# A change to a kernel

A Trainium2 kernel in Tile. Each change is traced through the code before it is run; then its result is given, and at the end why.

## The inputs

From the reference program:

~~~python
D_MODEL = 1024
BATCH = 1
SEQ = 256
DEPTH = 1
GRID_W = 64
CTX_LEN = 256
MIX_WIDTH = D_MODEL
ML_HEADS = 4
ML_WIDTH = MIX_WIDTH // 2
ML_V_DIM = ML_WIDTH // ML_HEADS
ML_QK_DIM = ML_V_DIM // 2
HG_WIDTH = MIX_WIDTH - ML_WIDTH
HG_EXPAND = 128
HG_HEADS = HG_WIDTH // HG_EXPAND
CHUNK = 64
CONV_K = 3
N_EXPERTS = 32
TOP_K = 4
D_EXPERT = D_MODEL
SWIGLU_LIMIT = 7.0
SWIGLU_ALPHA = 1.702
MOE_BLOCK = 256
EPS = 1e-6
IN_SPLITS = (2 * ML_HEADS * ML_QK_DIM, ML_WIDTH, ML_WIDTH, 4 * ML_HEADS, 2 * HG_WIDTH, HG_WIDTH, HG_WIDTH, HG_WIDTH)
IN_WIDTH = sum(IN_SPLITS)
kernel_name = 'hybrid_mlstm_hgrn2_moe_dit'
_drawn_inputs = setup_inputs
def setup_inputs(seed: int = 0) -> dict:
    key = jax.random.key(seed)
    ks = jax.random.split(key, 28)
    nrm = lambda k, shape, scale: jax.random.normal(k, shape, jnp.float32) * scale
    D = D_MODEL
    mlstm_gate_b = jnp.concatenate([
        nrm(ks[9], (DEPTH, 2, ML_HEADS), 0.1),
        jnp.linspace(3.0, 6.0, ML_HEADS) + nrm(ks[10], (DEPTH, 2, ML_HEADS), 0.1)], axis=1)
    return {
        'x': nrm(ks[0], (BATCH, SEQ, D), 1.0),
        'c': nrm(ks[1], (BATCH, D), 1.0),
        'ctx': nrm(ks[2], (BATCH, CTX_LEN, D), 1.0),
        'c_ctx': nrm(ks[3], (D,), 1.0),
        'w_ada': nrm(ks[4], (DEPTH, D, 6 * D), 0.5 * D ** -0.5),
        'b_ada': nrm(ks[5], (DEPTH, 6 * D), 0.02),
        'norm1_g': 1.0 + nrm(ks[6], (DEPTH, D), 0.02),
        'w_in': nrm(ks[7], (DEPTH, D, IN_WIDTH), D ** -0.5),
        'mlstm_conv': nrm(ks[8], (DEPTH, CONV_K, CONV_K, 2 * ML_HEADS * ML_QK_DIM), 1.0 / CONV_K),
        'mlstm_gate_b': mlstm_gate_b,
        'mlstm_norm_g': 1.0 + nrm(ks[11], (DEPTH, ML_WIDTH), 0.02),
        'hgrn_conv': nrm(ks[12], (DEPTH, CONV_K, CONV_K, 2 * HG_WIDTH), 1.0 / CONV_K),
        'hgrn_f_b': 1.0 + nrm(ks[13], (DEPTH, 2, HG_WIDTH), 0.5),
        'hgrn_lb_raw': nrm(ks[14], (DEPTH, HG_WIDTH), 0.5),
        'hgrn_norm_g': 1.0 + nrm(ks[15], (DEPTH, HG_WIDTH), 0.02),
        'w_out': nrm(ks[16], (DEPTH, MIX_WIDTH, D), MIX_WIDTH ** -0.5),
        'norm2_g': 1.0 + nrm(ks[17], (DEPTH, D), 0.02),
        'router_w': nrm(ks[18], (DEPTH, D, N_EXPERTS), D ** -0.5),
        'router_b': nrm(ks[19], (DEPTH, N_EXPERTS), 0.01),
        'w_gu': nrm(ks[20], (DEPTH, N_EXPERTS, D, 2 * D_EXPERT), D ** -0.5),
        'b_gu': nrm(ks[21], (DEPTH, N_EXPERTS, 2 * D_EXPERT), 0.02),
        'w_down': nrm(ks[22], (DEPTH, N_EXPERTS, D_EXPERT, D), D_EXPERT ** -0.5),
        'b_down': nrm(ks[23], (DEPTH, N_EXPERTS, D), 0.02),
        'final_g': 1.0 + nrm(ks[24], (D,), 0.02),
    }
def setup_inputs(seed=0):
    import zlib
    import numpy as np
    out = dict(_drawn_inputs(seed))
    spreads = {}
    factors = {'norm1_g': 5.671,
     'mlstm_norm_g': 200.0,
     'hgrn_f_b': 4.803,
     'hgrn_norm_g': 22.686,
     'router_b': 32.696,
     'b_gu': 64.0,
     'b_down': 200.0,
     'final_g': 22.297,
     'c_ctx': 4.8,
     'mlstm_conv': 2.745,
     'norm2_g': 30.024}
    for name, (base, spread) in spreads.items():
        noise = np.random.default_rng([zlib.crc32(name.encode()), seed]).standard_normal(out[name].shape)
        drawn = base * np.exp(spread * noise) if base else spread * noise
        out[name] = __import__('jax').numpy.asarray(drawn.astype(out[name].dtype))
    for name, factor in factors.items():
        out[name] = (out[name] * factor).astype(out[name].dtype)
    return out
~~~

## The kernel

This version passes the check below. Parts that the changes do not touch are left out, as marked.

~~~python
from contextlib import ExitStack
import numpy as np
import concourse.bass as bass
import concourse.tile as tile
from concourse import mybir
from concourse._compat import with_exitstack
FT = mybir.dt.float32
FR = mybir.dt.float32r
BF = mybir.dt.bfloat16
I32 = mybir.dt.int32
U8 = mybir.dt.uint8
AF = mybir.ActivationFunctionType
OP = mybir.AluOpType
AX = mybir.AxisListType
EPS = 1e-6
D = 1024
T = 256
NE = 32
CAP = 64
@with_exitstack
def tile_hybrid_backbone(
    ctx: ExitStack, tc: tile.TileContext,
# ... lines 23 to 29 stand in the diff
    act = nc.scalar.activation
    dve = nc.vector
    PSUM = bass.MemoryType.PSUM
    def dump(name, ap):
        if dbg is not None and name in dbg:
            nc.gpsimd.dma_start(dbg[name], ap)
    def bcast(src, n):
        return bass.AP(tensor=src.tensor, offset=src.offset, ap=[[0, 128], [1, n]])
    consts = ctx.enter_context(tc.tile_pool(name="consts", bufs=1))
    ring = ctx.enter_context(tc.tile_pool(name="ring", bufs=NR))
    split = ctx.enter_context(tc.tile_pool(name="split", bufs=SP))
    keep = ctx.enter_context(tc.tile_pool(name="keep", bufs=1))
    ident = consts.tile([128, 128], FT)
    jp = consts.tile([128, 128], I32)
    nc.gpsimd.iota(jp, pattern=[[1, 128]], base=0, channel_multiplier=-1)
    dve.tensor_scalar(ident, jp, 0.0, None, op0=OP.is_equal)
    ones = consts.tile([128, 128], FT)
    dve.memset(ones, 1.0)
    one_c = consts.tile([128, 1], FT)
    dve.memset(one_c, 1.0)
    fold2 = consts.tile([128, CAP], FT)
    dve.tensor_add(fold2, ident[:, :CAP], ident[:, CAP:])
    tri = consts.tile([128, 128], FT)
    dve.tensor_scalar(tri, jp, 0.0, None, op0=OP.is_gt)
# ... lines 54 to 56 left out
    sel = keep.tile([128, 2, NE], FT)
    gate = keep.tile([128, 2, NE], FT)
# ... lines 59 to 63 left out
    def evac(o, i):
        evac_i[0] += 1
        if evac_i[0] % 4:
            act(o, i, AF.Copy)
        else:
            dve.tensor_copy(o, i)
    splits = [0, None, 0, PRI]
    def halves(src):
        i = splits[0] % (SP + splits[2])
        splits[0] += 1
        p = split if i < SP else splits[1]
        wh = p.tile([128, 1024], FR, name="wh")
        wl = p.tile([128, 1024], FR, name="wl")
        with tc.high_priority(min(splits[3], tc.cur_priority)):
            act(wh, src, AF.Copy)
            dve.tensor_sub(wl, src, wh.bitcast(FT))
        return wh, wl
    def rsqrt(o, ssq, n, pool):
        v, w, t = [pool.tile(list(o.shape), FT, name=f"rs{i}", bufs=2) for i in range(3)]
        dve.tensor_scalar(v, ssq, 1.0 / n, EPS, op0=OP.mult, op1=OP.add)
        dve.tensor_scalar(t.bitcast(I32), v.bitcast(I32), 1, None, op0=OP.logical_shift_right)
        dve.tensor_scalar(w, v, -0.5, None, op0=OP.mult)
        dve.tensor_scalar(o.bitcast(I32), t.bitcast(I32), -1.0, float(0x5F3759DF), op0=OP.mult, op1=OP.add)
        for _ in range(3):
            if o.shape[-1] == 1 and len(o.shape) == 2:
                dve.scalar_tensor_tensor(t, o, w, o, op0=OP.mult, op1=OP.mult)
# ... lines 90 to 92 left out
            dve.scalar_tensor_tensor(o, t, 1.5, o, op0=OP.add, op1=OP.mult)
    rings = [None, 0]
    loaded = [0]
    def load_rows(w, r0, nr, c0, ncol):
        i = loaded[0] % (NR + rings[1])
        loaded[0] += 1
        t = (ring if i < NR else rings[0]).tile([128, 2048], FT, name="w")
        v = t.rearrange("p (a f) -> p a f", a=nr)
        nc.sync.dma_start(v, w[r0:r0 + 128 * nr, c0:c0 + ncol].rearrange("(a p) f -> p a f", p=128))
        return v
    front = ExitStack()
# ... lines 104 to 110 stand in the diff
    aacc = [fo.tile([128, D], FT, name=f"aacc{i}") for i in range(3)]
    hss = fo.tile([128, 2, 8], FT, name="hss")
    hr = fo.tile([128, 2, 8], FT, name="hr")
# ... lines 114 to 124 stand in the diff
    hl = ph.tile([128, 8, 512], FR, name="hl")
    front_x = ExitStack()
    px = front_x.enter_context(tc.tile_pool(name="px", bufs=1, side="right"))
    stc = fc.tile([16, 128], FT, name="stc")
    nc.scalar.dma_start(stc[0:8], c[0].rearrange("(b p) -> b p", p=128))
    nc.scalar.dma_start(stc[8:16], c_ctx.rearrange("(b p) -> b p", p=128))
    xin = px.tile([128, 4, D], FT, name="xin")
    wa = [load_rows(w_ada[0], 0, 2, 0, D)]
    nc.sync.dma_start(xin[:, 2:4], x[0].rearrange("(a p) d -> p a d", p=128))
    wa.append(load_rows(w_ada[0], 256, 2, 0, D))
# ... lines 135 to 140 left out
    col = {}
    def stage(name, src, j=0):
        nonlocal r
        n = src.shape[0]
        nc.gpsimd.dma_start(st[r:r + n, j, :], src)
        col[name] = r
        r += n
    stage("ba", b_ada[0, 0:2048].rearrange("(b p) -> b p", p=128))
    stage("g1n", norm1_g[0].rearrange("(b p) -> b p", p=128))
    stage("fb", hg_f_b[0].rearrange("a (b p) -> (a b) p", p=128))
    stage("lb", hg_lb[0].rearrange("(b p) -> b p", p=128))
# ... lines 152 to 157 stand in the diff
        nc.gpsimd.dma_start(gb[32 * g:32 * g + 4, :], ml_gate_b[0, g].rearrange("(h o) -> h o", o=1))
    ptr = bank()
    nc.tensor.transpose(ptr[:, 0:16], stc, ident[0:16, 0:16])
    silc = fc.tile([128, 16], FT, name="silc")
    act(silc, ptr[:, 0:16], AF.Sigmoid)
    dve.tensor_mul(silc, silc, ptr[:, 0:16])
    silr = fc.tile([128, 8, 4], FR, name="silr")
    silv = silc.rearrange("p (w k) -> p k w", w=2)
# ... lines 166 to 168 left out
    dve.tensor_add(fold4, ident[0:4, 0:2], ident[0:4, 2:4])
    ss = fc.tile([128, 4], FT, name="ss")
    r1 = fc.tile([128, 4], FT, name="r1")
    hT = px.tile([128, 8, 512], FT, name="hT")
    for g in (1, 0):
        for a in (2 * g, 2 * g + 1):
            act(hT[:, 2 * a:2 * a + 2].rearrange("p k t -> p (k t)"), xin[:, a], AF.Square, accum_out=ss[:, a:a + 1])
        rsqrt(r1[:, 2 * g:2 * g + 2], ss[:, 2 * g:2 * g + 2], D, fc)
# ... lines 177 to 183 stand in the diff
    ptr = bank()
    nc.tensor.transpose(ptr[:, 0:128], st[:, 0, :], ident)
    nc.tensor.transpose(ptr[:, 128:256], st[:, 1, :], ident)
    cols = fc.tile([128, 256], FT, name="cols")
    dve.tensor_copy(cols, ptr[:, :256])
    hc0 = 128 + col["hc"]
    wgh = px.tile([128, 8, 128], FR, name="wgh")
    wgl = px.tile([128, 8, 128], FR, name="wgl")
# ... lines 192 to 198 left out
    pa = [pj.tile([128, 512], FT, name="pj") for _ in range(4)]
    for g in range(2):
        for q in range(4):
            w = wa.pop(0) if wa else load_rows(w_ada[0], 256 * q, 2, g * D, D)
            for i in range(2):
                k = 2 * q + i
                wh, wl = halves(w[:, i])
                for n in range(2):
                    s = slice(n * 512, (n + 1) * 512)
                    mm(pa[2 * g + n][0:4, :], silr[:, k], wh[:, s], start=(k == 0), stop=False)
                    mm(pa[2 * g + n][0:4, :], silr[:, k], wl[:, s], start=False, stop=(k == 7))
    arow = px.tile([4, 2048], FT, name="arow")
    for n in range(4):
        (act(arow[:, n * 512:(n + 1) * 512], pa[n][0:4, :], AF.Copy) if n % 2 else
# ... lines 213 to 225 left out
    def proj_cols(c0, t0s, parts=None):
        ps = [pj.tile([128, 512], FT, name="pj") for _ in t0s]
        w = None if parts else load_rows(w_in[0], 0, 8, c0, 256)
        for i in range(2):
            wh, wl = parts[i] if parts else halves(w[:, 4 * i:4 * i + 4, :].rearrange("p a f -> p (a f)"))
# ... lines 231 to 239 left out
    def proj_tok(c0, tiles):
        ps = [pj.tile([128, 512], FT, name="pj") for _ in range(len(tiles) // 2)]
        w = load_rows(w_in[0], 0, 8, c0, 256)
        for i in range(2):
            wh, wl = halves(w[:, 4 * i:4 * i + 4, :].rearrange("p a f -> p (a f)"))
# ... lines 245 to 254 left out
    def conv_silu(ps, t0, taps, dst=None, scale=1.0):
# ... lines 256 to 259 left out
        pl = pre[:, 256:].rearrange("p (r c) -> p r c", c=64)
        al = ac[:, 256:].rearrange("p (r c) -> p r c", c=64)
        for i in range(3):
            for j in range(3):
# ... lines 264 to 266 left out
                co, ci, m = max(0, 1 - j), max(0, j - 1), 64 - abs(j - 1)
# ... lines 268 to 273 left out
        dst = ac[:, t0:] if dst is None else dst
# ... lines 275 to 277 left out
    for k in range(8):
# ... lines 279 to 282 left out
        last_hl = dve.tensor_sub(hl[:, k], hm, hh[:, k].bitcast(FT))
# ... lines 284 to 286 left out
    lbc = cols[:, col["lb"]:col["lb"] + 4]
    dve.tensor_sub(lbw, lbc, lbc)
    act(lbw, lbw, AF.Exp)
    dve.reciprocal(lb1, lbw)
    dve.tensor_mul(lbw, lbw, lb1)
    dve.tensor_sub(lb0, lbw, lbw)
    dve.tensor_scalar(lb1, lb0, -1.0, 1.0, op0=OP.mult, op1=OP.add)
# ... lines 294 to 303 left out
    for k in range(8):
        mm(pg, wgh[:, k], hh[:, k], start=(k == 0), stop=False)
        mm(pg, wgh[:, k], hl[:, k], start=False, stop=False)
        mm(pg, wgl[:, k], hh[:, k], start=False, stop=(k == 7))
    front_x.close()
    def rev(ap):
        return ap.rearrange("p (a t) -> p a t", a=2)[:, :, ::-1]
    fs = ExitStack()
    cp = fs.enter_context(tc.tile_pool(name="cp", bufs=1, reuse_waits="tile"))
    fw = fs.enter_context(tc.tile_pool(name="fw", bufs=2, reuse_waits="tile"))
    nc.gpsimd.memset(mv[:, :, :, 128:130], 1.0)
# ... lines 315 to 321 stand in the diff
    M_, mT = MM[0:R, 0, 0:256], MM[0:R, 1, 0:256]
    nc.gpsimd.memset(ig, 0.0)
    nc.gpsimd.memset(fg, 0.0)
    act(ig[0:4], pg[0:4], AF.Identity, bias=gb[0:4])
    act(ig[32:36].rearrange("p (a t) -> p a t", a=2), rev(pg[32:36]), AF.Identity, bias=gb[32:36])
    act(fg[0:4], pg[64:68], AF.Identity, bias=gb[64:68])
    act(fg[32:36].rearrange("p (a t) -> p a t", a=2), rev(pg[96:100]), AF.Identity, bias=gb[96:100])
    dump("ig", ig)
    dump("fg", fg)
    act(t0_, fg, AF.Abs)
    act(t0_, t0_, AF.Exp, scale=-1.0)
    act(t0_, t0_, AF.Ln, bias=one_c[:R])
    dve.scalar_tensor_tensor(fg, fg, 0.0, t0_, op0=OP.min, op1=OP.subtract)
# ... lines 335 to 337 left out
    dve.tensor_tensor_scan(F_, blk, fg, 0.0, op0=OP.mult, op1=OP.add)
    dve.tensor_sub(u_, ig, F_)
    umax = fc.tile([R, 4], FT, name="umax")
    dve.tensor_reduce(umax, u_.rearrange("p (b t) -> p b t", b=4), axis=AX.X, op=OP.max)
    gtot = fc.tile([R, 4], FT, name="gtot")
    dve.tensor_copy(gtot, F_[:, 127:512:128])
    mst = fc.tile([R, 4], FT, name="mst")
    dve.memset(mst, 0.0)
    for b in range(3):
        dve.scalar_tensor_tensor(mst[:, b + 1:b + 2], mst[:, b:b + 1], umax[:, b:b + 1], gtot[:, b:b + 1],
                                 op0=OP.max, op1=OP.add)
    for i in range(2):
        s = slice(256 + 128 * i, 384 + 128 * i)
        dve.tensor_tensor_scan(M_[:, 128 * i:128 * (i + 1)], u_[:, s], u_[:, s], mst[:, 2 + i:3 + i],
                               op0=OP.max, op1=OP.max)
    gs = fc.tile([R, 8], FT, name="gs")
# ... lines 354 to 356 left out
    dve.tensor_scalar(gs[:, 3:6], gs[:, 0:3], gtot[:, 2:3], None, op0=OP.add)
# ... lines 358 to 360 left out
    for a, b, sg in ((0, 4, 1), (32, 36, -1)):
        dve.tensor_tensor(BB[a:b, 0:3], u3[a:b, 0:3, ::sg], gs[a:b, 0:3].unsqueeze(2).to_broadcast([4, 3, 128]), op=OP.add)
        dve.tensor_tensor(BB[a:b, 3:7], u3[a:b, 0:4, ::sg], gs[a:b, 3:7].unsqueeze(2).to_broadcast([4, 4, 128]), op=OP.add)
    nc.gpsimd.memset(NM, 0.0)
    dve.tensor_add(mT, M_, F_[:, 256:])
    dve.tensor_scalar(NM[0:4], M_[0:4], -1.0, None, op0=OP.mult)
    dve.tensor_scalar(NM[32:36], M_[32:36, ::-1], -1.0, None, op0=OP.mult)
    dve.tensor_copy(BB[0:4, 7:9].rearrange("p a t -> p (a t)"), mT[0:4])
    dve.tensor_copy(BB[32:36, 7:9].rearrange("p a t -> p (a t)"), mT[32:36, ::-1])
    pbb = bank()
    for i in range(9):
        nc.tensor.transpose(pbb[:, i * R:(i + 1) * R], BB[:, i, :], ident[0:R, 0:R])
    dve.tensor_copy(bcol[:, 0:7], pbb[:, 0:7 * R].rearrange("p (i r) -> p i r", r=R))
# ... lines 374 to 382 stand in the diff
                h = 2 * hp + i
                b = col["fb"] + 4 * d_ + h
# ... lines 385 to 390 stand in the diff
            b = hc0 + 2 * hp + i
            conv_silu(ps[i], 256, lambda t, b=b: cols[:, b + 8 * t:b + 8 * t + 1], hq[:, i])
        ps = proj_cols(2064 + 256 * hp, (0, 0))
# ... lines 394 to 400 stand in the diff
        return fgt, hq, hv
# ... lines 402 to 408 stand in the diff
            act(WW[:, 3 * d_].rearrange("p (h t) -> p h t", h=2), fl[:, d_], AF.Identity, scale=-1.0, bias=one_c)
        dve.tensor_add(K0, WW[:, 0], WW[:, 3])
        for d_ in range(2):
            dve.tensor_mul(WW[:, 2 - d_].rearrange("p (h t) -> p h t", h=2), hq, fl[:, d_])
        dg = bass.AP(tensor=hsT.tensor, offset=hsT[:, 2:3, 0:1, 0:1].offset,
                     ap=[[hsT.ap[0][0], 128], [256, 2], [512 + 128, 2], [1, 128]])
        def four(p):
            return p.rearrange("p (h a t) -> p h a t", h=2, a=2)
        pd = bank()
        for h in range(2):
            for a in range(2):
                mm(pd[:, (2 * h + a) * 128:(2 * h + a + 1) * 128], K0[:, h * 256 + a * 128:h * 256 + (a + 1) * 128],
                   hq[:, h, a * 128:(a + 1) * 128], start=True, stop=True)
        act(dg, four(pd), AF.Copy)
        Tm = fl
        m = 1
# ... lines 425 to 432 stand in the diff
                act(ql.rearrange("p (b i j) -> p b i j", i=2, j=m),
                    bass.AP(tensor=WW.tensor, offset=WW[:, 1:2, 0:1].offset,
                            ap=[[wst, 128], [2 * m, 2 * bi], [512 + m, 2], [1, m]]), AF.Copy)
                pd = bank()
                for h in range(2):
                    for a in range(2):
                        o = h * 256 + a * 128
                        mm(pd[:, (2 * h + a) * 128:(2 * h + a + 1) * 128], kl[:, o:o + 128], ql[:, o:o + 128], start=True, stop=True)
                lm = lmask[:, m.bit_length() - 1]
                for h in range(2):
                    dve.copy_predicated(dg[:, h], lm.unsqueeze(1).to_broadcast([128, 2, 128]), four(pd)[:, h])
            else:
                pd = bank()
                for h in range(2):
                    o = h * 256
                    mm(pd[:, o:o + 128], WW[:, 0, o:o + 128], WW[:, 2, o + 128:o + 256], start=True, stop=True)
                    mm(pd[:, o + 128:o + 256], WW[:, 3, o + 128:o + 256], WW[:, 1, o:o + 128], start=True, stop=True)
                act(hsT[:, 2, :, 128:256], four(pd)[:, :, 0], AF.Copy)
                act(hsT[:, 3, :, 0:128], four(pd)[:, :, 1], AF.Copy)
# ... lines 452 to 455 left out
            def tot(i):
                if m == 1:
                    return Tm[:, :, :, i::2]
                return Tm[:, :, i::2].unsqueeze(3).to_broadcast([128, 2, 2 * bi, m])
# ... lines 460 to 478 left out
        kc = fgt[:, :, :, 0:256]
        sc = cp.tile([128, 2, 258], FT, name="sc")
        for d_ in range(2):
            e0 = 256 if d_ == 0 else 0
            nc.gpsimd.memset(sc[:, :, e0:e0 + 1], 1.0)
            for h in range(2):
                f = kc[:, d_, h]
                if d_ == 0:
                    dve.tensor_tensor_scan(sc[:, h, 255::-1], f[:, ::-1], f[:, ::-1], 1.0, op0=OP.mult, op1=OP.bypass)
                else:
                    dve.tensor_tensor_scan(sc[:, h, 1:257], f, f, 1.0, op0=OP.mult, op1=OP.bypass)
            act(kc[:, d_], kc[:, d_], AF.Identity, scale=-1.0, bias=one_c)
            o = 1 if d_ == 0 else 0
            last = dve.tensor_mul(kc[:, d_], kc[:, d_], sc[:, :, o:o + 256])
        for h in range(2):
            pc = bank()
            for s in range(2):
                for d_ in range(2):
                    mm(pc[:, s * 256:(s + 1) * 256], kc[:, d_, h, s * 128:(s + 1) * 128],
                       WW[:, 2 - d_, h * 256:(h + 1) * 256], start=(d_ == 0), stop=(d_ == 1))
            act(hsT[:, 0:2, h], pc.rearrange("p (s t) -> p s t", s=2), AF.Copy)
        for a in range(2):
            po = bank()
            for h in range(2):
                for kt in range(4):
                    mm(po[:, h * 128:(h + 1) * 128], hsT[:, kt, h, a * 128:(a + 1) * 128],
# ... lines 505 to 521 stand in the diff
            if b % 2 == 0:
                ps = proj_cols(128 * b, (256, 256) if b == 0 else (0, 0))
            taps = lambda t, b=b: cols[:, m0 + 4 * t + b:m0 + 4 * t + b + 1]
            if b < 2:
                conv_silu(ps[b % 2], 256, taps, mq[:, b], scale=64 ** -0.5)
            else:
                conv_silu(ps[b % 2], 0, taps, mk[:, b - 2])
    def mlstm_v():
        for i in range(2):
            ps = proj_tok(512 + 256 * i, (0, 1, 2, 3))
            for j in range(2):
                act(mv[:, 2 * j:2 * j + 2, 2 * i:2 * i + 2, 0:128], ps[j].rearrange("p a (h d) -> p a h d", h=2), AF.Copy)
    def out_gate(c0, f0, silu):
# ... lines 535 to 571 stand in the diff
        for h in hs:
            act(sqj, yy[:, a, (h % 4) * 128:(h % 4 + 1) * 128], AF.Square, accum_out=hss[:, a, h:h + 1])
        rsqrt(hr[:, a, hs[0]:hs[-1] + 1], hss[:, a, hs[0]:hs[-1] + 1], 128, ep)
# ... lines 575 to 646 stand in the diff
    ce = ep.tile([128, 2, NE], FT, name="ce")
# ... lines 648 to 662 stand in the diff
    def finish(a):
        dve.tensor_add(ss[:, a:a + 1], ss[:, a:a + 1], ss[:, 2 + a:3 + a])
        rsqrt(r1[:, a:a + 1], ss[:, a:a + 1], D, ep)
        for n in range(2):
            f = slice(n * 512, (n + 1) * 512)
            dve.scalar_tensor_tensor(h2[:, a, f], x2[:, a, f], r1[:, a:a + 1], sc2[:, f], op0=OP.mult, op1=OP.mult)
            last = dve.tensor_add(h2[:, a, f], h2[:, a, f], sh2[:, f])
        for k in range(0, 8, 4):
            p_ = bank()
            for i in range(4):
                nc.tensor.transpose(p_[:, i * 128:(i + 1) * 128], h2[:, a, (k + i) * 128:(k + i + 1) * 128], ident)
# ... lines 674 to 680 stand in the diff
        dve.tensor_scalar(sel[:, a], lg[:, a], v4, None, op0=OP.is_gt)
        dve.tensor_reduce(cg[:, a:a + 1], sel[:, a], axis=AX.X, op=OP.add)
        dve.tensor_scalar(cg[:, a:a + 1], cg[:, a:a + 1], -1.0, 4.0, op0=OP.mult, op1=OP.add)
        dve.tensor_scalar(eq[:, a], lg[:, a], v4, None, op0=OP.is_equal)
        dve.tensor_tensor_scan(ce[:, a], eq[:, a], eq[:, a], 0.0, op0=OP.add, op1=OP.bypass)
        dve.scalar_tensor_tensor(eq[:, a], ce[:, a], cg[:, a:a + 1], eq[:, a], op0=OP.is_le, op1=OP.mult)
        dve.tensor_add(sel[:, a], sel[:, a], eq[:, a])
        dve.tensor_scalar(nm[:, a:a + 1], top[:, a, 0:1], -1.0, None, op0=OP.mult)
        act(gate[:, a], lg[:, a], AF.Exp, bias=nm[:, a:a + 1])
        dve.scalar_tensor_tensor(gate[:, a], gate[:, a], 1.0, sel[:, a], op0=OP.mult, op1=OP.mult,
                                 accum_out=gsum[:, a:a + 1])
# ... lines 692 to 733 stand in the diff
    g2b = keep2.tile([128, D], FT)
    nc.gpsimd.dma_start(x2, x[0].rearrange("(a p) d -> p a d", p=128))
    ep2 = front.enter_context(tc.tile_pool(name="ep2", bufs=1, reuse_waits="tile"))
    hT2 = ep2.tile([128, 2, 8, 128], FT, name="hT2")
    bgs = ep2.tile([128, 4, 128], FT, name="bgs")
    nc.gpsimd.dma_start(bgs, b_gu[0].rearrange("e (b f) -> (e b) f", f=128).rearrange("(g p) f -> p g f", p=128))
# ... lines 740 to 755 stand in the diff
    p_ = bank()
    mm(p_[:, 0:NE], tri, sel[:, 0], start=True, stop=True)
    mm(p_[:, NE:2 * NE], ones, sel[:, 0], start=True, stop=False)
    mm(p_[:, NE:2 * NE], tri, sel[:, 1], start=False, stop=True)
    mm(p_[:, 2 * NE:3 * NE], ones, sel[:, 0], start=True, stop=False)
    mm(p_[:, 2 * NE:3 * NE], ones, sel[:, 1], start=False, stop=True)
    dve.scalar_tensor_tensor(posm.rearrange("p a e -> p (a e)"), p_[:, 0:2 * NE], 1.0,
                             sel.rearrange("p a e -> p (a e)"), op0=OP.add, op1=OP.mult)
    dve.tensor_scalar(posm, posm, -1.0, None, op0=OP.add)
    mx = ep.tile([1, 1], FT, name="mx")
    dve.tensor_copy(cnt_i[:, 0:NE], p_[0:1, 2 * NE:3 * NE])
    dve.tensor_reduce(mx, p_[0:1, 2 * NE:3 * NE], axis=AX.X, op=OP.max)
    dve.tensor_copy(cnt_i[:, NE:NE + 1], mx)
    p_ = bank()
    for a in range(2):
        nc.tensor.transpose(p_[0:NE, a * 128:(a + 1) * 128], gate[:, a], ident)
    act(gatT, p_[0:NE, 0:T], AF.Copy)
    dump("gate", gate)
    dump("posm", posm)
    row(3, g2b)
    front.close()
    back = ExitStack()
    eb = back.enter_context(tc.tile_pool(name="eb", bufs=2, reuse_waits="tile"))
    e1 = back.enter_context(tc.tile_pool(name="e1", bufs=1, reuse_waits="tile"))
    split2 = back.enter_context(tc.tile_pool(name="split2", bufs=SP2, reuse_waits="tile"))
    pu = back.enter_context(tc.tile_pool(name="pu", bufs=3, reuse_waits="tile", space=PSUM))
    splits[:] = [0, split2, SP2, 0]
    pm = back.enter_context(tc.tile_pool(name="pm", bufs=2, reuse_waits="tile", space=PSUM))
    def ebank():
        return pm.tile([128, 512], FT, name="pm")
    def dispatch(pos_of, gate_of, nj):
# ... lines 787 to 794 left out
        for k in range(0, 8, 4):
# ... lines 796 to 800 left out
            for j in range(nj):
                pv = p_[:, 0:4 * ns].rearrange("p (i j s) -> p i j s", i=4, j=nj)[:, :, j]
# ... lines 803 to 805 left out
        p_ = ebank()
# ... lines 807 to 810 left out
    def unit(native, wsrc, c0, lhs):
        ps = pu.tile([128, 1024], FT, name="pu")
        for q in range(4):
            w = load_rows(wsrc, q * 256, 2, c0, 1024)
            for i in range(2):
                k = 2 * q + i
                if k in native:
                    parts = ((lhs(k).bitcast(FT), w[:, i]),)
                else:
                    wh, wl = halves(w[:, i])
                    parts = ((lhs(k), wh), (lhs(k), wl))
# ... lines 822 to 827 left out
        p_ = ebank()
# ... lines 829 to 835 left out
    def expert(wg_, wd_, lhs, bias, yp, last=()):
# ... lines 837 to 845 left out
        act(sg, gl, AF.Sigmoid, scale=1.702)
# ... lines 847 to 858 left out
        ps = unit(last or nat[2], wd_, 0, lambda k: aT[:, k].rearrange("p q s -> p (q s)"))
# ... lines 860 to 916 left out
    def finale():
        fgt = ring.tile([128, 2048], FT, name="w")
# ... lines 919 to 950 left out
def kernel(x, c, ctx, c_ctx, w_ada, b_ada, norm1_g, w_in, mlstm_conv, mlstm_gate_b, mlstm_norm_g,
# ... lines 952 to 963 left out
    ins = {k: nc.dram_tensor(f"{k}_dram", v.shape, mybir.dt.from_np(v.dtype), kind="ExternalInput").ap()
# ... lines 965 to 971 left out
~~~

## The check

Each version is built for the chip and then run in the instruction-level simulator with its race detector on. The run must end, and the outputs must be finite and agree with the reference within bounds. A version can fail by a data race, a semaphore race, a deadlock, NaN or inf, wrong values, a read of memory that it has not written, or a refusal by the build. The simulator fills memory that was never written with NaN and refuses most reads of bytes that still belong to an earlier tile. Tile gives a tile its slot at its first write; tiles of one tag take their slots in the order in which the code first writes them, while other ready work may be reordered; a deadlock over slots is found when the kernel is built. The race detector takes semaphore waits and drains, with what follows from them, as order. Queue order serves between TensorE's matmuls and transposes, except in the row-tile case below; on another engine it does not order a compute instruction's write after an earlier compute instruction's read, whatever the distance. It also counts as data races, when nothing orders them, two engines on one PSUM bank and 32-partition quadrant, reads included; two matmuls from different row tiles of one tiling mode into one bank and quadrant; and two Pool instructions in which different Q7 cores both read or both write the same 16 partitions, the cores being counted from each operand's start partition. A wait on an engine's compute instruction covers its earlier compute instructions. Most reads of SBUF or PSUM bytes last written under another tensor's name are refused, padding included.

## Change 1, to the kernel above

~~~diff
--- before.py
+++ after.py
@@ -23,7 +23,7 @@
     x, c, cx, c_ctx, w_ada, b_ada, norm1_g, w_in, ml_conv, ml_gate_b, ml_norm_g,
     hg_conv, hg_f_b, hg_lb, hg_norm_g, w_out, norm2_g, router_w, router_b,
     w_gu, b_gu, w_down, b_down, final_g, out,
-    dbg=None, n_experts=NE, NR=5, NR2=6, SP=3, SP2=2, nat=((2, 5), (4,), (4,)), PJ=4, LASTN=(4, 7), NE_=11, PRI=100,
+    dbg=None, n_experts=NE, NR=5, NR2=6, SP=3, SP2=2, nat=((2, 5), (4,), (4,)), PJ=4, LASTN=(4, 7), NE_=6, PRI=100,
 ):
     nc = tc.nc
     mm = nc.tensor.matmul
@@ -104,7 +104,7 @@
     pj = front.enter_context(tc.tile_pool(name="pj", bufs=PJ, space=PSUM))
     ms = front.enter_context(tc.tile_pool(name="ms", bufs=1, space=PSUM))
     def bank(one=False):
-        return ms.tile([128, 512], FT, name="t", bufs=1) if one else ms.tile([128, 512], FT, name="m", bufs=7 - PJ)
+        return ms.tile([128, 512], FT, name="a" if one else "m", bufs=2)
     fc = front.enter_context(tc.tile_pool(name="fc", bufs=1))
     fo = front.enter_context(tc.tile_pool(name="fo", bufs=1))
     yh = fo.tile([128, 2, 512], FT, name="yh")
@@ -114,11 +114,10 @@
     R = 36
     bcol = fo.tile([128, 9, R], FT, name="bcol")
     NM = fo.tile([R, 256], FT, name="NM")
-    right_m = ExitStack()
-    fm = right_m.enter_context(tc.tile_pool(name="fm", bufs=1, side="right"))
-    mq = fm.tile([128, 2, 256], FT, name="mq")
-    mk = fm.tile([128, 2, 512], FT, name="mk")
-    mv = fm.tile([128, 4, 4, 130], FT, name="mv")
+    ym = fo.tile([128, 2, 512], FT, name="ym")
+    mq = fo.tile([128, 2, 256], FT, name="mq")
+    mk = fo.tile([128, 2, 512], FT, name="mk")
+    mv = fo.tile([128, 4, 4, 130], FT, name="mv")
     right = ExitStack()
     ph = right.enter_context(tc.tile_pool(name="ph", bufs=1, side="right"))
     hh = ph.tile([128, 8, 512], FR, name="hh")
@@ -152,6 +151,8 @@
     stage("mc", ml_conv[0].rearrange("i j (b p) -> (i j b) p", p=128))
     r = 0
     stage("hc", hg_conv[0].rearrange("i j (b p) -> (i j b) p", p=128), 1)
+    stage("mg", ml_norm_g[0].rearrange("(b p) -> b p", p=128), 1)
+    stage("hg", hg_norm_g[0].rearrange("(b p) -> b p", p=128), 1)
     gb = fc.tile([128, 1], FT, name="gb")
     nc.gpsimd.memset(gb, 0.0)
     for g in range(4):
@@ -177,7 +178,7 @@
         for a in (2 * g, 2 * g + 1):
             dve.tensor_scalar(xin[:, a], xin[:, a], r1[:, a:a + 1], None, op0=OP.mult)
     for k in range(8):
-        pb = bank()
+        pb = bank(k % 2)
         for a in range(4):
             nc.tensor.transpose(pb[:, a * 128:(a + 1) * 128], xin[:, a, k * 128:(k + 1) * 128], ident)
         (act(hT[:, k, :], pb, AF.Copy) if k % 2 else dve.tensor_copy(hT[:, k, :], pb))
@@ -315,7 +316,7 @@
     big = cp.tile([128, 4, 2, 256], FT, name="hsT").rearrange("p a h t -> p (a h) t")
     WW = cp.tile([128, 4, 512], FT, name="WW")
     ig, fg, t0_, blk = [big[0:R, 2 * i:2 * i + 2].rearrange("p a t -> p (a t)") for i in range(4)]
-    F_ = fw.tile([128, 512], FT, name="kl")[0:R]
+    F_ = fw.tile([128, 512], FT, name="kl", bufs=1)[0:R]
     u_ = WW[0:R, 3]
     BB = WW[0:R, 0:3].rearrange("p a t -> p (a t)")[:, 0:1152].rearrange("p (a t) -> p a t", t=128)
     MM = cp.tile([128, 2, 258], FT, name="sc")
@@ -374,9 +375,9 @@
     act(bcol[:, 7:9], pbb[:, 7 * R:9 * R].rearrange("p (i r) -> p i r", r=R), AF.Exp, scale=-1.0)
     dump("bcol", bcol)
     def hgrn_inputs(hp, parts=None):
-        fgt = cp.tile([128, 2, 2, 512], FT, name="fgt", bufs=2)
-        hq = cp.tile([128, 2, 256], FT, name="hq", bufs=2)
-        hv = cp.tile([128, 4, 256], FT, name="hv", bufs=2)
+        fgt = cp.tile([128, 2, 2, 512], FT, name="fgt")
+        hq = cp.tile([128, 2, 256], FT, name="hq")
+        hv = cp.tile([128, 4, 256], FT, name="hv")
         for d_, c0 in ((0, 2576), (1, 3088)):
             ps = proj_cols(c0 + 256 * hp, (0, 0), None if d_ else parts)
             for i in range(2):
@@ -385,6 +386,7 @@
                 act(fgt[:, d_, i], ps[i], AF.Sigmoid, bias=cols[:, b:b + 1])
                 act(fgt[:, d_, i], fgt[:, d_, i], AF.Identity, scale=lb1[:, h:h + 1], bias=lb0[:, h:h + 1])
         if hp == 0:
+            gemv(2, aacc[0], last_hl)
             gemv(4, aacc[1], last_hl)
         ps = proj_cols(1552 + 256 * hp, (256, 256))
         for i in range(2):
@@ -394,7 +396,7 @@
         for i in range(2):
             b = hc0 + 4 + 2 * hp + i
             vi = conv_silu(ps[i], 0, lambda t, b=b: cols[:, b + 8 * t:b + 8 * t + 1])
-            pv = bank(True)
+            pv = bank()
             for a in range(4):
                 nc.tensor.transpose(pv[:, a * 128:(a + 1) * 128], vi[:, a * 128:(a + 1) * 128], ident)
             act(hv[:, :, i * 128:(i + 1) * 128], pv.rearrange("p (a d) -> p a d", a=4), AF.Copy)
@@ -402,7 +404,7 @@
     def hgrn_scan(hp, fgt, hq, hv):
         hsT = cp.tile([128, 4, 2, 256], FT, name="hsT")
         WW = cp.tile([128, 4, 512], FT, name="WW")
-        K0 = fw.tile([128, 512], FT, name="kl")
+        K0 = fw.tile([128, 512], FT, name="kl", bufs=1)
         wst = WW.ap[0][0]
         fl = fgt[:, :, :, 256:512]
         for d_ in range(2):
@@ -425,8 +427,8 @@
         while m <= 128:
             bi = 128 // m
             if m <= 64:
-                kl = fw.tile([128, 512], FT, name="kl")
-                ql = fw.tile([128, 512], FT, name="ql")
+                kl = fw.tile([128, 512], FT, name="kl", bufs=1)
+                ql = fw.tile([128, 512], FT, name="ql", bufs=1)
                 act(kl.rearrange("p (b i j) -> p b i j", i=2, j=m),
                     bass.AP(tensor=WW.tensor, offset=WW[:, 0:1, 0:1].offset,
                             ap=[[wst, 128], [2 * m, 2 * bi], [1536 + m, 2], [1, m]]), AF.Copy)
@@ -505,17 +507,16 @@
                        hv[:, kt, h * 128:(h + 1) * 128], start=(kt == 0), stop=(kt == 3))
             act(yh[:, a, 256 * hp:256 + 256 * hp], po[:, 0:256], AF.Copy)
         return last
-    def gemv(i, dst, after, parts=1):
-        nc.gpsimd.memset(dst, 0.0)
-        nc.gpsimd.dma_start(dst[0:1, :], b_ada[0:1, i * D:(i + 1) * D])
-        for q in range(4):
+    def gemv(i, dst, after, qs=range(4)):
+        if qs[0] == 0:
+            nc.gpsimd.memset(dst, 0.0)
+            nc.gpsimd.dma_start(dst[0:1, :], b_ada[0:1, i * D:(i + 1) * D])
+        for q in qs:
             w = load_rows(w_ada[0], 256 * q, 2, i * D, D)
             for j in range(2):
                 k = 2 * q + j
-                for f in range(parts):
-                    s = slice(f * D // parts, (f + 1) * D // parts)
-                    with tc.issue_after(after.ins):
-                        dve.scalar_tensor_tensor(dst[:, s], w[:, j, s], silc[:, k:k + 1], dst[:, s], op0=OP.mult, op1=OP.add)
+                with tc.issue_after(after.ins):
+                    dve.scalar_tensor_tensor(dst, w[:, j], silc[:, k:k + 1], dst, op0=OP.mult, op1=OP.add)
     def mlstm_qk():
         m0 = col["mc"]
         for b in range(4):
@@ -535,37 +536,99 @@
         for i in range(2):
             ps = proj_tok(c0 + 256 * i, (2, 3))[0]
             o = og[:, :, f0 + 256 * i:f0 + 256 * i + 256]
-            act(o, ps, AF.Sigmoid)
             if silu:
+                act(o, ps, AF.Sigmoid)
                 dve.tensor_mul(o, o, ps)
-    gemv(2, aacc[0], last_hl)
+            else:
+                act(o, ps, AF.Copy)
     h0 = hgrn_inputs(0, first)
     scan_end = hgrn_scan(0, *h0)
+    mlstm_qk()
+    mlstm_v()
     h1 = hgrn_inputs(1)
     gemv(3, aacc[2], scan_end)
-    mlstm_v()
-    hgrn_scan(1, *h1)
-    mlstm_qk()
+    fp = right.enter_context(tc.tile_pool(name="dp", bufs=1, side="right"))
+    idb = fp.tile([128, 128], BF, name="idb")
+    dve.tensor_copy(idb, ident)
+    mneg = fp.tile([128, 2, 128], BF, name="mneg")
+    for d_, op in ((0, OP.is_lt), (1, OP.is_gt)):
+        nc.gpsimd.tensor_scalar(mneg[:, d_], jp, 0.0, -1e30, op0=op, op1=OP.mult)
+    last_e = [None, None]
+    def mlstm(tau):
+        ts = slice(tau * 128, (tau + 1) * 128)
+        msT = fp.tile([128, 4, 4, 128], FT, name="msT")
+        for a in range(4):
+            p2 = [bank(True), bank(True)]
+            for b in range(2):
+                for i in range(2):
+                    q = slice(64 * i, 64 * i + 64)
+                    mm(p2[i][:, b * 128:(b + 1) * 128], mk[q, b, a * 128:(a + 1) * 128], mq[q, b, ts], start=True, stop=True)
+            for i in range(2):
+                act(msT[:, a, i::2], p2[i][:, 0:256].rearrange("p (b t) -> p b t", b=2), AF.Copy)
+        for d_ in range(2):
+            B = 2 + (tau if d_ == 0 else 1 - tau)
+            keys_ = [((0, 1, 2, 3)[b] if d_ == 0 else (1, 0, 3, 2)[b], b + (3 if B == 3 else 0)) for b in range(B + 1)]
+            for hp in range(2):
+                r0 = 2 * hp + 32 * d_
+                pn = bank(True)
+                for i in range(4):
+                    mm(pn[:, i * 128:(i + 1) * 128], ident[0:R, r0 + i % 2:r0 + i % 2 + 1].to_broadcast([R, 128]), NM[:, ts],
+                       start=(i == 0), stop=(i < 2), skip_group_check=True)
+                mm(pn[:, 256:512].rearrange("p (i t) -> p i t", i=2), idb, mneg[:, d_].unsqueeze(1).to_broadcast([128, 2, 128]),
+                   start=False, stop=True, skip_group_check=True)
+                AT = []
+                for b, (kt, ci) in enumerate(keys_):
+                    E_ = fp.tile([128, 2, 128], FT, name="E_", bufs=NE_)
+                    for i in range(2):
+                        c0 = (2 * (b == B) + i) * 128
+                        last_e[1] = act(E_[:, i], pn[:, c0:c0 + 128], AF.Exp, bias=bcol[:, ci, r0 + i:r0 + i + 1])
+                    dve.tensor_mul(E_, E_, msT[:, kt, 2 * hp:2 * hp + 2])
+                    AT.append(E_)
+                po = bank(True)
+                for i in range(2):
+                    for j, (kt, _) in enumerate(keys_):
+                        mm(po[:, i * 130:(i + 1) * 130], AT[j][:, i], mv[:, kt, 2 * hp + i], start=(j == 0), stop=(j == B))
+                dn = fp.tile([128, 2], FT, name="dn", bufs=2)
+                pov = po[:, 0:260].rearrange("p (i v) -> p i v", v=130)
+                act(dn, pov[:, :, 128], AF.Abs)
+                dve.tensor_max(dn, dn, bcol[:, 7 + tau, r0:r0 + 2])
+                dve.reciprocal(dn, dn)
+                for i in range(2):
+                    o = ym[:, tau, (2 * hp + i) * 128:(2 * hp + i + 1) * 128]
+                    if d_ == 0:
+                        dve.tensor_scalar(o, pov[:, i, 0:128], dn[:, i:i + 1], None, op0=OP.mult)
+                    else:
+                        dve.scalar_tensor_tensor(o, pov[:, i, 0:128], dn[:, i:i + 1], o, op0=OP.mult, op1=OP.add)
+    mlstm(0)
+    mlstm(1)
+    og = mv.rearrange("p a h v -> p (a h v)")[:, 0:2 * D].rearrange("p (a f) -> p a f", a=2)
+    g1b, sc2, sh2 = aacc[0:3]
+    def row(i, dst):
+        for n in range(2):
+            f = slice(n * 512, (n + 1) * 512)
+            p_ = bank(True)
+            mm(p_, ones, aacc[i][:, f], start=True, stop=True)
+            act(dst[:, f], p_, AF.Identity, bias=one_c) if i == 1 else act(dst[:, f], p_, AF.Copy)
+    for i in range(3):
+        row(i, aacc[i])
+    scan_end = hgrn_scan(1, *h1)
     dump("yh", yh)
     dump("mq", mq)
     dump("mk", mk)
     dump("mv", mv)
     fs.close()
     ep = front.enter_context(tc.tile_pool(name="ep", bufs=1, reuse_waits="tile"))
-    ym = ep.tile([128, 2, 512], FT, name="ym")
     aacc.append(ep.tile([128, D], FT, name="aacc3"))
-    ngb = ep.tile([128, D], FT, name="ngb")
-    nc.gpsimd.dma_start(ngb[:, 0:512], bcast(ml_norm_g, 512))
-    nc.gpsimd.dma_start(ngb[:, 512:1024], bcast(hg_norm_g, 512))
-    n2b = ep.tile([128, D], FT, name="n2b")
-    nc.gpsimd.dma_start(n2b, bcast(norm2_g, D))
+    n2b = ring.tile([128, 2048], FT, name="w")[:, 0:D]
+    loaded[0] += 1
+    nc.sync.dma_start(n2b, bcast(norm2_g, D))
+    dve.tensor_mul(sc2, sc2, n2b)
     rw = ep.tile([128, 8, NE], FT, name="rw")
     nc.gpsimd.dma_start(rw, router_w[0].rearrange("(a p) e -> p a e", p=128))
     rb = ep.tile([128, NE], FT, name="rb")
     nc.gpsimd.dma_start(rb, bcast(router_b, NE))
     yTh = ep.tile([128, 4, T], FR, name="yTh")
     yTl = ep.tile([128, 4, T], FR, name="yTl")
-    og = ep.tile([128, 2, D], FT, name="og")
     def normed(a, hs):
         yy = ym if hs[0] == 0 else yh
         sqj = ep.tile([128, 128], FT, name="sqj")
@@ -575,72 +638,6 @@
         for h in hs:
             s = slice((h % 4) * 128, (h % 4 + 1) * 128)
             dve.scalar_tensor_tensor(yy[:, a, s], yy[:, a, s], hr[:, a, h:h + 1], og[:, a, h * 128:(h + 1) * 128], op0=OP.mult, op1=OP.mult)
-    fp = fs.enter_context(tc.tile_pool(name="dp", bufs=1, reuse_waits="tile"))
-    idb = fp.tile([128, 128], BF, name="idb")
-    dve.tensor_copy(idb, ident)
-    mneg = fp.tile([128, 2, 4, 128], BF, name="mneg")
-    for d_, op in ((0, OP.is_lt), (1, OP.is_gt)):
-        for h in range(4):
-            nc.gpsimd.tensor_scalar(mneg[:, d_, h], jp, 0.0, -1e30, op0=op, op1=OP.mult)
-    msT = fp.tile([128, 4, 4, 256], FT, name="msT")
-    for a in range(4):
-        p2 = [bank(), bank()]
-        for b in range(2):
-            for i in range(2):
-                q = slice(64 * i, 64 * i + 64)
-                mm(p2[i][:, b * 256:(b + 1) * 256], mk[q, b, a * 128:(a + 1) * 128], mq[q, b], start=True, stop=True)
-        for i in range(2):
-            evac(msT[:, a, i::2], p2[i].rearrange("p (b t) -> p b t", b=2))
-    mh = ym
-    last_e = [None]
-    def mlstm(tau):
-        for d_ in range(2):
-            B = 2 + (tau if d_ == 0 else 1 - tau)
-            pn = bank()
-            for h in range(4):
-                r_ = 32 * d_ + h
-                mm(pn[:, h * 128:(h + 1) * 128], ident[0:R, r_:r_ + 1].to_broadcast([R, 128]), NM[:, tau * 128:(tau + 1) * 128],
-                   start=(h == 0), stop=False, skip_group_check=True)
-            keys_ = [((0, 1, 2, 3)[b] if d_ == 0 else (1, 0, 3, 2)[b], b + (3 if B == 3 else 0)) for b in range(B + 1)]
-            AT = {}
-            for b, (kt, ci) in enumerate(keys_):
-                if b == B:
-                    mm(pn, idb, mneg[:, d_].rearrange("p h t -> p (h t)"), start=False, stop=True, skip_group_check=True)
-                for hp in range(2):
-                    E_ = fp.tile([128, 2, 128], FT, name="E_", bufs=NE_)
-                    for i in range(2):
-                        rr = 2 * hp + i + 32 * d_
-                        act(E_[:, i], pn[:, (2 * hp + i) * 128:(2 * hp + i + 1) * 128], AF.Exp, bias=bcol[:, ci, rr:rr + 1])
-                    last_e[0] = dve.tensor_mul(E_, E_, msT[:, kt, 2 * hp:2 * hp + 2, tau * 128:(tau + 1) * 128])
-                    AT[hp, b] = E_
-            for hp in range(2):
-                po = bank()
-                for i in range(2):
-                    h = 2 * hp + i
-                    for j, (kt, _) in enumerate(keys_):
-                        mm(po[:, i * 130:(i + 1) * 130], AT[hp, j][:, i], mv[:, kt, h], start=(j == 0), stop=(j == B))
-                dn = fp.tile([128, 2], FT, name="dn", bufs=2)
-                pov = po[:, 0:260].rearrange("p (i v) -> p i v", v=130)
-                act(dn, pov[:, :, 128], AF.Abs)
-                rr = 2 * hp + 32 * d_
-                dve.tensor_max(dn, dn, bcol[:, 7 + tau, rr:rr + 2])
-                dve.reciprocal(dn, dn)
-                for i in range(2):
-                    o = mh[:, tau, (2 * hp + i) * 128:(2 * hp + i + 1) * 128]
-                    if d_ == 0:
-                        dve.tensor_scalar(o, pov[:, i, 0:128], dn[:, i:i + 1], None, op0=OP.mult)
-                    else:
-                        dve.scalar_tensor_tensor(o, pov[:, i, 0:128], dn[:, i:i + 1], o, op0=OP.mult, op1=OP.add)
-    g1b, sc2, sh2 = aacc[0:3]
-    def row(i, dst):
-        for n in range(2):
-            f = slice(n * 512, (n + 1) * 512)
-            p_ = bank(True)
-            mm(p_, ones, aacc[i][:, f], start=True, stop=True)
-            if i == 1:
-                dve.scalar_tensor_tensor(dst[:, f], p_, 1.0, n2b[:, f], op0=OP.add, op1=OP.mult)
-            else:
-                act(dst[:, f], p_, AF.Copy)
     lg = ep.tile([128, 2, NE], FT, name="lg")
     top = ep.tile([128, 2, 8], FT, name="top")
     eq = ep.tile([128, 2, NE], FT, name="eq")
@@ -648,15 +645,32 @@
     cg = ep.tile([128, 2], FT, name="cg")
     nm = ep.tile([128, 2], FT, name="nm")
     gsum = ep.tile([128, 2], FT, name="gsum")
-    def project(a):
+    def turned(a, y, n0, ks):
         p_ = bank(True)
         for k in range(4):
-            nc.tensor.transpose(p_[:, k * 128:(k + 1) * 128], ym[:, a, k * 128:(k + 1) * 128], ident)
-        act(hT2[:, a, 0:4], p_.rearrange("p (k t) -> p k t", k=4), AF.Copy)
+            nc.tensor.transpose(p_[:, k * 128:(k + 1) * 128], y[:, a, k * 128:(k + 1) * 128], ident)
+        s = slice(a * 128, (a + 1) * 128)
+        for k in range(4):
+            g = cols[:, n0 + k:n0 + k + 1]
+            pk = p_[:, k * 128:(k + 1) * 128]
+            if k in ks:
+                act(yTh[:, k, s], pk, AF.Copy, scale=g)
+                dve.scalar_tensor_tensor(yTl[:, k, s], pk, g, yTh[:, k, s].bitcast(FT), op0=OP.mult, op1=OP.subtract)
+            else:
+                act(hT2[:, a, k], pk, AF.Copy, scale=g)
+    def through(a, k, wh, wl, n, start=False):
+        s, f = slice(a * 128, (a + 1) * 128), slice(n * 512, (n + 1) * 512)
+        mm(po_[a][n], yTh[:, k, s], wh[:, f], start=start, stop=False)
+        mm(po_[a][n], yTh[:, k, s], wl[:, f], start=False, stop=False)
+        mm(po_[a][n], yTl[:, k, s], wh[:, f], start=False, stop=False)
+    def project(a):
+        normed(a, range(4, 8))
+        turned(a, yh, 128 + col["hg"], range(3))
         for n in range(2):
             f = slice(n * 512, (n + 1) * 512)
-            for k in range(4):
-                mm(po_[a][n], hT2[:, a, k], wo[k // 2][:, k % 2, f], start=False, stop=(k == 3))
+            for k in range(3):
+                through(a, k, *wo[k], n)
+            mm(po_[a][n], hT2[:, a, 3], wo[3][:, f], start=False, stop=True)
             dve.tensor_mul(h2[:, a, f], po_[a][n], g1b[:, f])
             dve.tensor_add(x2[:, a, f], x2[:, a, f], h2[:, a, f])
             act(h2[:, a, f], x2[:, a, f], AF.Square, accum_out=ss[:, 2 * n + a:2 * n + a + 1])
@@ -674,7 +688,7 @@
             act(hT2[:, a, k:k + 4], p_.rearrange("p (i t) -> p i t", i=4), AF.Copy)
         pl = bank()
         for k in range(8):
-            mm(pl[:, 0:NE], hT2[:, a, k], rw[:, k], start=(k == 0), stop=(k == 7))
+            last_e[1] = mm(pl[:, 0:NE], hT2[:, a, k], rw[:, k], start=(k == 0), stop=(k == 7))
         dve.tensor_add(lg[:, a], pl[:, 0:NE], rb)
         v4 = top[:, a, 3:4]
         dve.max(top[:, a], lg[:, a])
@@ -692,42 +706,33 @@
         dve.reciprocal(gsum[:, a:a + 1], gsum[:, a:a + 1])
         dve.tensor_scalar(gate[:, a], gate[:, a], gsum[:, a:a + 1], None, op0=OP.mult)
         return last
-    mlstm(0)
-    mlstm(1)
-    row(0, g1b)
-    row(1, sc2)
-    out_gate(3600, 512, True)
     out_gate(1024, 0, False)
+    gemv(5, aacc[3], scan_end)
+    out_gate(3600, 512, False)
     right.close()
+    with tc.issue_after(last_e[1].ins):
+        act(og[:, :, 0:512], og[:, :, 0:512], AF.Sigmoid)
     for a in range(2):
-        dve.tensor_mul(og[:, a], og[:, a], ngb)
-        normed(a, range(4, 8))
-    for k in range(0, 4, 2):
-        p_ = bank(True)
-        for i in range(2):
-            for a in range(2):
-                nc.tensor.transpose(p_[:, (2 * i + a) * 128:(2 * i + a + 1) * 128],
-                                    yh[:, a, (k + i) * 128:(k + i + 1) * 128], ident)
-        pv = p_.rearrange("p (i t) -> p i t", i=2)
-        act(yTh[:, k:k + 2], pv, AF.Copy)
-        dve.tensor_sub(yTl[:, k:k + 2], pv, yTh[:, k:k + 2].bitcast(FT))
+        normed(a, range(4))
+        turned(a, ym, 128 + col["mg"], range(4))
     po_ = [[pj.tile([128, 512], FT, name="pj") for _ in range(2)] for _ in range(2)]
     for q in range(2):
-        w = load_rows(w_out[0], 512 + q * 256, 2, 0, D)
+        w = load_rows(w_out[0], q * 256, 2, 0, D)
         for i in range(2):
             k = 2 * q + i
             wh, wl = halves(w[:, i])
             for a in range(2):
-                s = slice(a * 128, (a + 1) * 128)
                 for n in range(2):
-                    f = slice(n * 512, (n + 1) * 512)
-                    mm(po_[a][n], yTh[:, k, s], wh[:, f], start=(k == 0), stop=False)
-                    mm(po_[a][n], yTh[:, k, s], wl[:, f], start=False, stop=False)
-                    mm(po_[a][n], yTl[:, k, s], wh[:, f], start=False, stop=False)
-    wo = [load_rows(w_out[0], q * 256, 2, 0, D) for q in range(2)]
-    row(2, sh2)
-    fs.close()
-    right_m.close()
+                    through(a, k, wh, wl, n, k == 0)
+    wo = [load_rows(w_out[0], 512 + q * 256, 2, 0, D) for q in range(2)]
+    wo = [halves(wo[0][:, 0]), halves(wo[0][:, 1]), halves(wo[1][:, 0]), wo[1][:, 1]]
+    for a in range(2):
+        gp = og[:, a, 512:]
+        t_ = ep.tile([128, 512], FT, name="gp")
+        sg_ = act(t_, gp, AF.Sigmoid)
+        dve.tensor_mul(gp, gp, t_)
+    with tc.issue_after(sg_.ins):
+        act(ss[:, 0:1], one_c, AF.Exp)
     keep2 = ctx.enter_context(tc.tile_pool(name="keep2", bufs=1, side="right", reuse_waits="tile"))
     x2 = keep2.tile([128, 2, D], FT)
     h2 = keep2.tile([128, 2, D], FT)
@@ -740,16 +745,14 @@
     rings[:] = [ctx.enter_context(tc.tile_pool(name="ring2", bufs=NR2, side="right", reuse_waits="tile")), NR2]
     loaded[0] = 0
     for a in range(2):
-        normed(a, range(4))
         project(a)
     finish(0)
     p_ = bank(True)
     for g in range(4):
         nc.tensor.transpose(p_[:, g * 128:(g + 1) * 128], bgs[:, g], ident)
     act(bgT, p_, AF.Copy)
-    gemv(5, aacc[3], last_e[0], 2)
     finish(1)
-    dump("mh", mh)
+    dump("ym", ym)
     dump("x2", x2)
     dump("h2", h2)
     dump("lg", lg)
~~~

### Trace

1. The hunks in order:
 - `NE_` goes from 11 to 6 (tag `E_`).
 - PSUM: tags `t` x1 and `m` x3 become `a` x2 and `m` x2; `pj` stays 4.
 - `ym`, `mq`, `mk`, `mv` move into `fo`; `right_m` and `fm` go.
 - Norm gains `mg` and `hg` are staged in `st[:, 1]`. The `hT` transposes alternate tags.
 - `F_`, `K0`, `kl`, `ql` take `bufs=1`; so do `fgt`, `hq`, `hv`.
 - `gemv(2)` moves into `hgrn_inputs(0)`; `pv` moves to tag `m`; `gemv` gains `qs`.
 - `out_gate` stores raw copies when `silu` is false.
 - `mlstm` is rewritten in pool `dp` on the right and runs before the second scan. `og` becomes a view of `mv`.
 - `row` runs in place on `aacc`; `n2b` takes a ring slot.
 - The w_out halves swap: mLSTM rows are accumulated first, HGRN rows in `project`, with gains applied in `turned`.
 - `gemv(5)` moves earlier, and an Exp into `ss[:, 0:1]` is added.

2. PSUM: 4 `pj` + 2 `a` + 2 `m` = 8 banks, the same as 4 + 1 + 3. Does any printed code hold three of a tag? `p2 = [bank(True), bank(True)]` holds two, both copied by `act` before the next trip. Then `pn` takes one slot and `po` the other. The next `pn` waits for Exps that precede it. In `hgrn_scan`, `pd`, `pc` and `po` are each evacuated in turn. No printed cycle. `pg` is allocated in lines left out.

3. Staged gains: `r = 0`, then `hc` takes 9*8 = 72 rows, `mg` rows 72..75, `hg` 76..79, all below 128. `cols` holds group 1 from column 128, so `128 + col["mg"]` = 200 and `128 + col["hg"]` = 204. Both are copied by `dve.tensor_copy(cols, ptr[:, :256])` before use. The two stages precede the transposes in the code.

4. `bufs=1` on `kl`: `F_` is last read by `tensor_add(mT, M_, F_[:, 256:])`, before `K0`. `K0` is last read by the `pd` matmuls before the m=1 `kl`. At m=2, the `kl` write waits for the m=1 matmuls. `fgt`, `hq`, `hv`: `h1` is made after `hgrn_scan(0, *h0)` is written out, so its slot wait points backwards. `h1` then stays live through `mlstm`, which takes nothing from `cp`. No cycle.

5. `E_` with 6 slots: `B` is at most 3, so `AT` holds 4 tiles. The next `hp` needs 4 more; its third waits for the first tile's `po` matmuls, which depend only on earlier work. Closed.

6. `mlstm` arithmetic. `msT` is [key, tile, head, 128 queries]. `p2[i]` column block b is head 2b+i and goes to `msT[:, a, i::2]`, so b=0,1 gives heads i and i+2. In `pn`, i=0..3 uses row `r0 + i % 2` with `r0 = 2*hp + 32*d_`: columns 0..255 are plain and 256..511 masked. Does start only at i=0 suffice? By the Trainium skill's PSUM page it clears the bank's bits, so i=1,2,3 overwrite their own columns, and the mask matmul adds at 256..511. `c0 = (2*(b == B) + i)*128` picks 256 and 384 only for the last key tile. At tau=0, d_=0: B=2, last kt=2, the first latent tile, the diagonal one. At tau=1, d_=1: B=2, keys 1,0,3, the last being 3, again diagonal. At tau=1, d_=0: B=3, last kt=3. At tau=0, d_=1: B=3, keys 1,0,3,2, the last being 2. Right.

7. Row tiles: `p2[0]` takes contraction rows 0..63 and `p2[1]` rows 64..127, in two banks. Each trip takes two tiles of tag `a`, and any change of user passes an `act` read of the bank, which orders it by semaphore. `pn` has R=36 rows from partition 0 followed by 128 rows from partition 0, both starting at row 0. No pair from different row tiles of one mode shares a bank unordered.

8. `og = mv...[:, 0:2*D]`: `mv` has 4*4*130 = 2080 words, 2048 used. Its bytes are written by `out_gate` after the `po` matmuls' reads, under the same tensor, so Tile sees the overlap. `out_gate(1024, 0)` fills 0..511 and `out_gate(3600, 512)` fills 512..1023 for both a. Sigmoid is then applied to the first half, and x*sigmoid(x) to the second through `t_`. The second half is finished before `normed(a, range(4, 8))` in `project`. Closed.

9. `row(i, aacc[i])`: the matmul reads `aacc[i][:, f]`, then `act` overwrites it; n=1 touches other columns. i=1 adds one through the Identity bias, and `tensor_mul(sc2, sc2, n2b)` gives (1+s)*norm2_g, as before. `aacc[1]` holds gemv(4) and `aacc[2]` gemv(3). `aacc[3]` is appended before `gemv(5, aacc[3], scan_end)` and read by `row(3, g2b)` later. `scan_end` is by then the second scan's end, already issued. `n2b` is loaded into all 128 partitions; `loaded[0] += 1` keeps the ring count.

10. Output projection: `through` adds yTh*wh, yTh*wl and yTl*wh. k=0 of the mLSTM half starts each of the four `po_` banks, and k=3 of the HGRN half stops them. w_out rows 0..511 meet `ym` with `mg`, and rows 512..1023 meet `yh` with `hg`. Three `halves` are held against SP=3, with none taken after them until the last read. `wo[1][:, 1]` stays in its ring slot and no `load_rows` falls between. In `turned(a, yh, ..., range(3))`, `hT2[:, a, 3]` is written and read by the native matmul, both operands fp32. Rewriting `yTh[:, k, s]` waits for the earlier matmuls.

11. Operand rules. `scalar_tensor_tensor` takes `pk` as its one PSUM tensor, with `g` and `yTh` from SBUF. `act(..., AF.Copy, scale=g)` carries a [128,1] scale; the Trainium skill's ScalarE page allows a scale as a per-partition pointer. Whether the builder accepts it with Copy is not printed. ACT and DVE both read the one bank in `turned`; Tile orders same-bank pairs. The gpsimd `tensor_scalar` touches only SBUF.

12. `issue_after(last_e[1].ins)` names the last mLSTM Exp at that point, an ACT instruction already issued; the later matmul handle is set only in `finish`. The Exp into `ss[:, 0:1]` is overwritten by the n=0 Square accumulator of `project(0)`, which follows it.

13. Lifetimes: `dp` is pushed on `right` after `ph`, with `px` already closed. `right.close()` comes after the last `proj_tok`, which needs `hh`/`hl`, and after `mlstm`. `fs.close()` follows scan 1. `ep` never reads `cp`. `turned(a, ym, ...)` runs before `ep2` exists but with ks=range(4) never touches `hT2`.

14. Space late: `fo` gains 4096+2048+4096+8320 = 18560 B. `ep` loses 4096+4096+4096+8192 = 20480 and gains 2048 for `gp`. Net +128 B beside `keep2` and `ring2`; the total cannot be formed from printed lines. A rough sum lands near 210 KB against about 212,800 B. Scan phase: `fo` +18560, `fm` -14464, `cp` -14336, `kl`/`ql` -4096, `dp` +15168, net about +0.8 KiB. The `px` phase gains 4 KiB; its printed tiles leave room. A small residual risk.

15. Weighing: no printed line yields a race, a stale read or a wrong index. The riskiest new access is the write of `og` over `mv`, closed by the shared tensor and by its place after both `mlstm` calls. What remains is tightness of space and the Copy scale operand. The forecast is that the version passes.

Verdict before the run: it passes the check (chance of passing: 80 in 100).

### Result

The version passed the check.

## Why change 1 passed

A near version read memory that it had not written, or went out of bounds:

~~~text
RuntimeError: Attempt to read data for psum tensor pj_2763 (id: 116) accessed memory that's potentially conflicting with
  - pj_2426 (line 242, id: 110)
~~~

From that version to this one:

~~~diff
--- before.py
+++ after.py
@@ -659,7 +659,7 @@
             else:
                 act(hT2[:, a, k], pk, AF.Copy, scale=g)
-    def through(a, k, wh, wl, n):
+    def through(a, k, wh, wl, n, start=False):
         s, f = slice(a * 128, (a + 1) * 128), slice(n * 512, (n + 1) * 512)
-        mm(po_[a][n], yTh[:, k, s], wh[:, f], start=False, stop=False)
+        mm(po_[a][n], yTh[:, k, s], wh[:, f], start=start, stop=False)
         mm(po_[a][n], yTh[:, k, s], wl[:, f], start=False, stop=False)
         mm(po_[a][n], yTl[:, k, s], wh[:, f], start=False, stop=False)
@@ -724,5 +724,5 @@
             for a in range(2):
                 for n in range(2):
-                    through(a, k, wh, wl, n)
+                    through(a, k, wh, wl, n, k == 0)
     wo = [load_rows(w_out[0], 512 + q * 256, 2, 0, D) for q in range(2)]
     wo = [halves(wo[0][:, 0]), halves(wo[0][:, 1]), halves(wo[1][:, 0]), wo[1][:, 1]]
~~~

The fragile place is the first write into each of the four `po_` banks. The old kernel opened them with `start=(k == 0)` on the first `yTh` by `wh` matmul. The new `through` serves both halves of w_out, and `project` calls it with the default `start=False`, because there the bank already holds the mLSTM sum. So only the first loop may open the bank, and it does so by `through(a, k, wh, wl, n, k == 0)`.

The near version passed no such flag and hard-coded `start=False`. Its message says that reading psum tensor `pj_2763` conflicts with `pj_2426`: a new `pj` tile whose bytes still belong to an earlier tile of the same tag. An accumulating matmul reads its destination, so this is likely the first matmul of a `po_` tile.

With the start at k=0 only, the bits of each bank are cleared once, `wl`, `yTl` and k=1 to 3 add, then HGRN k=0 to 2 and the native k=3 with `stop=True` add on top. On a chip the near version would likely add stale projections to the output; not run.

The trace in hindsight. The forecast was right. Step 10 decided it: "k=0 of the mLSTM half starts each of the four `po_` banks", which is exactly the flag whose absence broke the near version. The recounts agree: 72 conv rows and gains at 200 and 204, 2080 words in `mv`, +18560 B in `fo`, +128 B late, +832 B in the scan phase. The pass settles for the build the doubts of steps 11 and 14: Copy with a [128,1] scale is accepted, and the pools fit. Step 14's "near 210 KB" and the room in the `px` phase rested on tiles partly left out. Step 2 left `pg` open for the same reason.

To carry over. When an accumulation over PSUM that a `start=True` opens is reordered or moved into a shared helper, check that the matmul now issued first in each bank and quadrant, and no later one of that group, carries `start=True`.
